# First prompt group's expert-key scoring: two-tile steps for the upper heads, no second pass over the peer weights, semaphore bases recounted

A Trainium2 kernel in raw Bass, reviewed for correctness before it was run.

## The reference

~~~python
import jax, jax.numpy as jnp
from jax import lax
import numpy as np
D_MODEL = 1024
BATCH = 1
SEQ = 1024
DEPTH = 1
DEC_BATCH = 8
DEC_SEQ = 8
PAST_LEN = 4096
PAGE_SIZE = 128
POOL_WINDOWS = (2, 4, 8, 16)
POOL_GROUPS = len(POOL_WINDOWS)
POOL_GROUP_DIM = D_MODEL // 8
POOL_DIM = POOL_GROUPS * POOL_GROUP_DIM
POOL_STATE = max(POOL_WINDOWS) - 1
N_HEADS = 8
QK_NOPE = 64
QK_ROPE = 32
QK_HEAD = QK_NOPE + QK_ROPE
V_HEAD = 64
Q_LORA = 384
KV_LORA = 256
ATTN_DIM = N_HEADS * V_HEAD
ROPE_THETA = 10000.0
SCALE = QK_HEAD ** -0.5
Q_BLOCK = 128
NEG = -1e30
N_BRANCH = 2
OFF_KV = Q_LORA
OFF_KR = OFF_KV + KV_LORA
OFF_POOL = OFF_KR + QK_ROPE
OFF_GATE = OFF_POOL + POOL_DIM
IN_COLS = OFF_GATE + N_BRANCH * D_MODEL
PEER_HEADS = 8
PEER_NKEYS = 128
PEER_EXPERTS = PEER_NKEYS * PEER_NKEYS
PEER_QDIM = 256
PEER_HALF = PEER_QDIM // 2
PEER_TOPK = 16
PEER_BLOCK = 128
EPS = 1e-6
kernel_name = 'pool_mla_peer_hybrid_step'
def rmsnorm(x, w):
    x32 = x.astype(jnp.float32)
    y = x32 * lax.rsqrt(jnp.mean(x32 * x32, axis=-1, keepdims=True) + EPS)
    return (y * w.astype(jnp.float32)).astype(x.dtype)
def rope(x, pos):
    half = QK_ROPE // 2
    inv_freq = ROPE_THETA ** (-jnp.arange(half, dtype=jnp.float32) / half)
    ang = pos.astype(jnp.float32)[:, None] * inv_freq[None, :]
    cos = jnp.cos(ang)[:, None, :]
    sin = jnp.sin(ang)[:, None, :]
    x32 = x.astype(jnp.float32)
    x1, x2 = x32[..., :half], x32[..., half:]
    return jnp.concatenate([x1 * cos - x2 * sin, x1 * sin + x2 * cos], axis=-1).astype(x.dtype)
def mixer_projections(xn, pos, p):
    proj = jnp.einsum('btd,de->bte', xn, p['w_in'])
    q_lat = proj[..., :OFF_KV]
    kv_lat = proj[..., OFF_KV:OFF_KR]
    k_rope = proj[..., OFF_KR:OFF_POOL]
    u_pool = proj[..., OFF_POOL:OFF_GATE]
    gates = proj[..., OFF_GATE:]
    q = jnp.einsum('btr,rhd->bthd', rmsnorm(q_lat, p['q_lat_norm_w']), p['w_q_up'])
    q = jnp.concatenate([q[..., :QK_NOPE], rope(q[..., QK_NOPE:], pos)], axis=-1)
    q = rmsnorm(q, p['q_norm_w'])
    c = rmsnorm(kv_lat, p['kv_lat_norm_w'])
    kr = rope(k_rope[:, :, None, :], pos)[:, :, 0, :]
    return q, c, kr, u_pool, gates
def mla_keys(c, kr, p):
    k_nope = jnp.einsum('btc,chd->bthd', c, p['w_uk'])
    kr_b = jnp.broadcast_to(kr[:, :, None, :], k_nope.shape[:-1] + (QK_ROPE,))
    return rmsnorm(jnp.concatenate([k_nope, kr_b], axis=-1), p['k_norm_w'])
def prompt_attention(q, c, kr, p):
    B, S = q.shape[:2]
    k = mla_keys(c, kr, p)
    v = jnp.einsum('btc,chd->bthd', c, p['w_uv'])
    key_pos = jnp.arange(S)
    def block(i):
        q_blk = lax.dynamic_slice_in_dim(q, i * Q_BLOCK, Q_BLOCK, axis=1)
        s = jnp.einsum('bqhd,bthd->bhqt', q_blk, k).astype(jnp.float32) * SCALE
        q_pos = i * Q_BLOCK + jnp.arange(Q_BLOCK)
        s = jnp.where(key_pos[None, :] <= q_pos[:, None], s, NEG)
        pr = jax.nn.softmax(s, axis=-1).astype(v.dtype)
        return jnp.einsum('bhqt,bthd->bqhd', pr, v)
    o = lax.map(block, jnp.arange(S // Q_BLOCK))
    return o.transpose(1, 0, 2, 3, 4).reshape(B, S, ATTN_DIM)
def online_update(m, l, acc, s, c):
    m_new = jnp.maximum(m, jnp.max(s, axis=-1))
    corr = jnp.exp(m - m_new)
    pr = jnp.exp(s - m_new[..., None])
    l_new = l * corr + jnp.sum(pr, axis=-1)
    acc_new = acc * corr[..., None] + jnp.einsum('bhqt,btc->bhqc', pr, c.astype(jnp.float32))
    return m_new, l_new, acc_new
def sample_attention(q, c_new, kr_new, ckv_pages, kr_pages, page_table, p):
    DB, Q = q.shape[:2]
    def page_step(carry, phys):
        m, l, acc = carry
        c_pg = ckv_pages[phys]
        k_pg = mla_keys(c_pg, kr_pages[phys], p)
        s = jnp.einsum('bqhd,bthd->bhqt', q, k_pg).astype(jnp.float32) * SCALE
        return online_update(m, l, acc, s, c_pg), None
    init = (jnp.full((DB, N_HEADS, Q), NEG, jnp.float32),
            jnp.zeros((DB, N_HEADS, Q), jnp.float32),
            jnp.zeros((DB, N_HEADS, Q, KV_LORA), jnp.float32))
    (m, l, acc), _ = lax.scan(page_step, init, page_table.T)
    k_new = mla_keys(c_new, kr_new, p)
    s = jnp.einsum('bqhd,bthd->bhqt', q, k_new).astype(jnp.float32) * SCALE
    s = jnp.where(jnp.tril(jnp.ones((Q, Q), bool)), s, NEG)
    m, l, acc = online_update(m, l, acc, s, c_new)
    lat = (acc / l[..., None]).astype(c_new.dtype)
    o = jnp.einsum('bhqc,chd->bqhd', lat, p['w_uv'])
    return o.reshape(DB, Q, ATTN_DIM)
def pool_mix(u_full, n_new, p):
    B, L = u_full.shape[:2]
    u32 = u_full.astype(jnp.float32)
    cs = jnp.concatenate([jnp.zeros_like(u32[:, :1]), jnp.cumsum(u32, axis=1)], axis=1)
    rows = np.arange(L - n_new, L)
    outs = []
    for g, w in enumerate(POOL_WINDOWS):
        lo_c, hi_c = g * POOL_GROUP_DIM, (g + 1) * POOL_GROUP_DIM
        hi = rows + 1
        lo = np.maximum(hi - w, 0)
        cnt = (hi - lo).astype(np.float32)
        mean = (cs[:, hi, lo_c:hi_c] - cs[:, lo, lo_c:hi_c]) / cnt[None, :, None]
        outs.append(mean - u32[:, rows, lo_c:hi_c])
    z = jnp.stack(outs, axis=2).astype(u_full.dtype)
    z = jnp.einsum('bngc,gcd->bngd', z, p['pool_lin_w']).reshape(B, n_new, POOL_DIM)
    return z * p['pool_scale']
def peer(xn, p):
    B, T, D = xn.shape
    n_tok = B * T
    xt = xn.reshape(n_tok, D)
    q = jnp.einsum('nd,de->ne', xt, p['peer_w_q']).reshape(n_tok, PEER_HEADS, 2, PEER_HALF)
    s = jnp.einsum('nhpd,hpkd->nhpk', q, p['peer_keys']).astype(jnp.float32)
    s_top, i_top = lax.top_k(s, PEER_TOPK)
    cand = (s_top[:, :, 0, :, None] + s_top[:, :, 1, None, :]).reshape(n_tok, PEER_HEADS, PEER_TOPK * PEER_TOPK)
    cand_id = (i_top[:, :, 0, :, None] * PEER_NKEYS + i_top[:, :, 1, None, :]).reshape(n_tok, PEER_HEADS, PEER_TOPK * PEER_TOPK)
    best, pos = lax.top_k(cand, PEER_TOPK)
    expert = jnp.take_along_axis(cand_id, pos, axis=-1)
    gate = jax.nn.softmax(best, axis=-1).astype(xn.dtype)
    n_pad = (-n_tok) % PEER_BLOCK
    nb = (n_tok + n_pad) // PEER_BLOCK
    xb = jnp.pad(xt, ((0, n_pad), (0, 0))).reshape(nb, PEER_BLOCK, D)
    eb = jnp.pad(expert.reshape(n_tok, -1), ((0, n_pad), (0, 0))).reshape(nb, PEER_BLOCK, PEER_HEADS * PEER_TOPK)
    gb = jnp.pad(gate.reshape(n_tok, -1), ((0, n_pad), (0, 0))).reshape(nb, PEER_BLOCK, PEER_HEADS * PEER_TOPK)
    def block(args):
        xk, ek, gk = args
        u = p['peer_u'][ek]
        v = p['peer_v'][ek]
        a = jax.nn.gelu(jnp.einsum('td,ted->te', xk, u))
        return jnp.einsum('te,ted->td', gk * a, v)
    out = lax.map(block, (xb, eb, gb)).reshape(nb * PEER_BLOCK, D)[:n_tok]
    return out.reshape(B, T, D)
def merge_and_channel_mix(x, attn, pool, gates, p):
    br_attn = jnp.einsum('bte,ed->btd', attn, p['w_attn_br'])
    br_pool = jnp.einsum('btc,cd->btd', pool, p['w_pool_br'])
    mixed = jax.nn.sigmoid(gates[..., :D_MODEL]) * br_attn + jax.nn.sigmoid(gates[..., D_MODEL:]) * br_pool
    h = x + jnp.einsum('btd,de->bte', mixed, p['w_out'])
    return h + peer(rmsnorm(h, p['norm2_w']), p)
def setup_inputs(seed: int = 0) -> dict:
    key = jax.random.key(seed)
    ks = jax.random.split(key, 32)
    n_pages = PAST_LEN // PAGE_SIZE
    n_used = DEC_BATCH * n_pages
    n_phys = n_used + n_used // 4
    nrm = lambda k, shape, s: jax.random.normal(k, shape, jnp.float32) * s
    gain = lambda k, n: 1.0 + nrm(k, (DEPTH, n), 0.05)
    page_table = jax.random.permutation(ks[5], n_phys)[:n_used].reshape(DEC_BATCH, n_pages).astype(jnp.int32)
    return {
        'x_prompt': nrm(ks[0], (BATCH, SEQ, D_MODEL), 1.0),
        'x_sample': nrm(ks[1], (DEC_BATCH, DEC_SEQ, D_MODEL), 1.0),
        'cache_ckv': nrm(ks[2], (DEPTH, n_phys, PAGE_SIZE, KV_LORA), 1.0),
        'cache_krope': nrm(ks[3], (DEPTH, n_phys, PAGE_SIZE, QK_ROPE), 1.0),
        'state_pool': nrm(ks[4], (DEPTH, DEC_BATCH, POOL_STATE, POOL_DIM), 1.0),
        'page_table': page_table,
        'norm1_w': gain(ks[6], D_MODEL),
        'w_in': nrm(ks[7], (DEPTH, D_MODEL, IN_COLS), D_MODEL ** -0.5),
        'q_lat_norm_w': gain(ks[8], Q_LORA),
        'w_q_up': nrm(ks[9], (DEPTH, Q_LORA, N_HEADS, QK_HEAD), Q_LORA ** -0.5),
        'kv_lat_norm_w': gain(ks[10], KV_LORA),
        'w_uk': nrm(ks[11], (DEPTH, KV_LORA, N_HEADS, QK_NOPE), KV_LORA ** -0.5),
        'w_uv': nrm(ks[12], (DEPTH, KV_LORA, N_HEADS, V_HEAD), KV_LORA ** -0.5),
        'q_norm_w': gain(ks[13], QK_HEAD),
        'k_norm_w': gain(ks[14], QK_HEAD),
        'w_attn_br': nrm(ks[15], (DEPTH, ATTN_DIM, D_MODEL), ATTN_DIM ** -0.5),
        'pool_lin_w': nrm(ks[16], (DEPTH, POOL_GROUPS, POOL_GROUP_DIM, POOL_GROUP_DIM), POOL_GROUP_DIM ** -0.5),
        'pool_scale': 1.0 + nrm(ks[17], (DEPTH, POOL_DIM), 0.1),
        'w_pool_br': nrm(ks[18], (DEPTH, POOL_DIM, D_MODEL), POOL_DIM ** -0.5),
        'w_out': nrm(ks[19], (DEPTH, D_MODEL, D_MODEL), D_MODEL ** -0.5),
        'norm2_w': gain(ks[20], D_MODEL),
        'peer_w_q': nrm(ks[21], (DEPTH, D_MODEL, PEER_HEADS * PEER_QDIM), D_MODEL ** -0.5),
        'peer_keys': nrm(ks[22], (DEPTH, PEER_HEADS, 2, PEER_NKEYS, PEER_HALF), PEER_HALF ** -0.5),
        'peer_u': nrm(ks[23], (DEPTH, PEER_EXPERTS, D_MODEL), D_MODEL ** -0.5),
        'peer_v': nrm(ks[24], (DEPTH, PEER_EXPERTS, D_MODEL), PEER_HEADS ** -0.5),
    }
def reference(x_prompt, x_sample, cache_ckv, cache_krope, state_pool, page_table,
              norm1_w, w_in, q_lat_norm_w, w_q_up, kv_lat_norm_w, w_uk, w_uv, q_norm_w, k_norm_w,
              w_attn_br, pool_lin_w, pool_scale, w_pool_br, w_out, norm2_w,
              peer_w_q, peer_keys, peer_u, peer_v):
    B, S = x_prompt.shape[:2]
    DB, Q = x_sample.shape[:2]
    pos_p = jnp.arange(S)
    pos_s = PAST_LEN + jnp.arange(Q)
    xp, xs = x_prompt, x_sample
    ckv_p, kr_p, pool_p, ckv_s, kr_s, pool_s = [], [], [], [], [], []
    for l in range(DEPTH):
        p = dict(norm1_w=norm1_w[l], w_in=w_in[l], q_lat_norm_w=q_lat_norm_w[l], w_q_up=w_q_up[l],
                 kv_lat_norm_w=kv_lat_norm_w[l], w_uk=w_uk[l], w_uv=w_uv[l], q_norm_w=q_norm_w[l],
                 k_norm_w=k_norm_w[l], w_attn_br=w_attn_br[l], pool_lin_w=pool_lin_w[l],
                 pool_scale=pool_scale[l], w_pool_br=w_pool_br[l], w_out=w_out[l], norm2_w=norm2_w[l],
                 peer_w_q=peer_w_q[l], peer_keys=peer_keys[l], peer_u=peer_u[l], peer_v=peer_v[l])
        q, c, kr, u_pool, gates = mixer_projections(rmsnorm(xp, p['norm1_w']), pos_p, p)
        attn = prompt_attention(q, c, kr, p)
        pool = pool_mix(u_pool, S, p)
        xp = merge_and_channel_mix(xp, attn, pool, gates, p)
        ckv_p.append(c)
        kr_p.append(kr)
        pool_p.append(u_pool[:, S - POOL_STATE:])
        q, c, kr, u_pool, gates = mixer_projections(rmsnorm(xs, p['norm1_w']), pos_s, p)
        attn = sample_attention(q, c, kr, cache_ckv[l], cache_krope[l], page_table, p)
        u_full = jnp.concatenate([state_pool[l].astype(u_pool.dtype), u_pool], axis=1)
        pool = pool_mix(u_full, Q, p)
        xs = merge_and_channel_mix(xs, attn, pool, gates, p)
        ckv_s.append(c)
        kr_s.append(kr)
        pool_s.append(u_full[:, -POOL_STATE:])
    return (xp, xs, jnp.stack(ckv_p), jnp.stack(kr_p), jnp.stack(pool_p),
            jnp.stack(ckv_s), jnp.stack(kr_s), jnp.stack(pool_s))
_drawn_inputs = setup_inputs
def setup_inputs(seed=0):
    import zlib
    import numpy as np
    out = dict(_drawn_inputs(seed))
    spreads = {}
    factors = {'cache_krope': 3.771, 'q_lat_norm_w': 6.219, 'q_norm_w': 5.526, 'k_norm_w': 5.947}
    for name, (base, spread) in spreads.items():
        noise = np.random.default_rng([zlib.crc32(name.encode()), seed]).standard_normal(out[name].shape)
        drawn = base * np.exp(spread * noise) if base else spread * noise
        out[name] = __import__('jax').numpy.asarray(drawn.astype(out[name].dtype))
    for name, factor in factors.items():
        out[name] = (out[name] * factor).astype(out[name].dtype)
    return out
~~~

## The kernel before

This version passed the check below.

Parts that the change does not touch are left out, as marked.

~~~python
from contextlib import ExitStack
import concourse.bass as bass
from concourse import mybir
F32 = mybir.dt.float32
U32 = mybir.dt.uint32
I32 = mybir.dt.int32
ALU = mybir.AluOpType
ACT = mybir.ActivationFunctionType
AX = mybir.AxisListType.X
ds = bass.ds
D, SEQ, DB, DQ = 1024, 1024, 8, 8
P = 128
KD = D // P
NS = DB * DQ
TOK = SEQ + NS
PT = SEQ // P
H, DN, DR, DH = 8, 64, 32, 96
QL, KL = 384, 256
G, STATE = 4, 15
PAD = 16
PAGE, NPAGES, NPHYS = 128, 32, 320
GP = 4
NK, TOPK = 128, 16
GROUPS = NPAGES // GP
PGW = KL + 1 + DR
NEXP = NK * NK
ROUTES = PT * H + H // 2
NU = ROUTES * TOPK
NEG = -1e30
LOWEST = -3.0e38
EPS = 1e-6
GELU_CUBE = 0.044715
RING = 10
VRING = 12
DIAGS = 3
LAG = 20
SLOTS = NU + LAG
PAGE_SLOTS = 7
SAMPLE_SLOTS = 6 + 20 + 4 * KD + 4 * H
KEY_AT = (1, 2, 3, 5, 6)
# ... lines 41 to 56 left out
GROUPS_OF = (2, 3, 3)
CONSTS = [("ident", P), ("ones", P), ("causal", P), ("page_mask", NS), ("iota16", TOPK), ("w1", KD), ("wq_lat", 3),
          ("wkv", 2), ("wqk", 2), ("q_norm", 2), ("k_norm", 2), ("pool_scale", G), ("half_scale", G), ("invcnt", G * PAD), ("eps", 1),
          ("stack", 32), ("pick_pair", 14), ("pick_quad", 12)]
CONST_COLS = sum(w for _, w in CONSTS)
SCRATCH = 4096
TOP = 52400 + (16384 - SCRATCH) // 4
N_IDS = ROUTES * TOPK
ROUTE_AT = TOP - 1600
LATE = ROUTE_AT - 2 * N_IDS
SPREAD = LATE - 6 * P
HALO = SPREAD - G * PAD
GROUP_WORDS = 20064
XREP = 0
def build(nc, I, O):
    with ExitStack() as ctx:
        ar = Arena(ctx.enter_context(nc.sbuf_tensor("arena", [P, TOP], F32)))
        const = ctx.enter_context(nc.sbuf_tensor("const", [P, CONST_COLS], F32))
# ... lines 75 to 79 left out
        for name, shape in (("new_rows", [NS, KL + DR]), ("s_dram", [ROUTES, P, 2 * NK]), ("h_dram", [TOK, D]), ("xn2_dram", [TOK, D]),
                            ("xns_dram", [P, KD, NS]), ("zls_dram", [P, G, NS]), ("qls_dram", [P, 2, H * NS]), ("qrs_dram", [DR, H * NS]),
                            ("kn_dram", [H * DN, SEQ]), ("kr_dram", [H * DR, SEQ]), ("vv_dram", [SEQ, H * DN])):
            env[name] = nc.dram_tensor(name, shape, F32, kind="Internal").ap()
        sem = lambda n: ctx.enter_context(nc.semaphore(n))
        ps = ctx.enter_context(nc.psum_tensor("ps", [P, 8, 512], F32))
# ... lines 86 to 109 left out
        @block.gpsimd
        def _(pool):
            main = Main("POOL", pool, ex.pool(pool))
            pg.clear(main, pr)
# ... lines 114 to 147 left out
LOAD_AT, EIGHT_AT, SIXTEEN_AT, PAIRS_AT, EXPERTS_AT = ({found_at(u) + late: u for u in range(4, ROUTES)} for late in (-4, 0, 2, 4, 7))
# ... lines 149 to 175 left out
    def to(self, slot):
        return self.eng
class Plan:
    def __init__(self, base, rate):
        self.base, self.t, self.rate, self.begin, self.end = base, base, rate, {}, {}
    def piece(self, name, us, lead=0):
        if self.base is None:
            return
        self.t += lead
        self.begin[name] = self.t
        self.t += us / self.rate
        self.end[name] = self.t
    def at(self, name, part=0.0):
        if self.base is None:
            return 0
        return int(self.begin[name] + part * (self.end[name] - self.begin[name]))
    def after(self, name, more=0):
        if self.base is None:
            return 0
        return int(self.end[name]) + 1 + more
def steps_before(i):
    return 16 * i + (16 if i else 0)
def stores_before(i):
    return 16 * i + (H if i else 0)
def peers_before(r, i):
    return 16 * ((6, 5, 5)[r] * i + ((3, 3, 2)[r] if i else 0))
class Group:
    def __init__(self, i, tile0, tiles, base, rate):
        self.i, self.tile0, self.tiles, self.base = i, tile0, tiles, base
        self.T, self.first, self.last = tiles * P, i == 0, tile0 + tiles == PT
        self.N = self.T + (NS if self.first else 0)
        self.col0 = tile0 * P
        self.units = [(h, t) for h in range(H) for t in range(tiles)]
        if self.first:
            self.steps = [(j, 0, 1) for j in range(2 * H)] + [(j, 1, 2) for j in range(H, 2 * H)] + [(j, 1, 2) for j in range(H)]
        else:
            self.steps = [(j, 0, tiles) for j in range(2 * H)]
        self.sets0, self.stores0 = steps_before(i), stores_before(i)
        self.unit0 = H * tile0
        mm, p = 0.9 * self.N / 512, Plan(base, rate)
        mt = 0.9 * self.T / 512
        self.p = p
        p.piece("sum_x", 8 * mm, 1)
        for j in range(11):
            if j == 4:
                p.piece("sum_q", 3 * mm)
            if j == 7:
                p.piece("sum_kv", 2 * mm)
            p.piece(f"chunk{j}", 8 * mm, 2 if j == 0 else 0)
        for u in range(4):
            p.piece(f"k{u}", 3 * mm, 0.3 if u >= 2 else 0)
        p.piece("pick_k", 2 * mm, 0.5)
        for t in range(tiles):
            p.piece(f"v{t}", 1.8)
        for s in range(6):
            p.piece(f"sk{s}", mm, 0.2 if s >= 2 else 0)
# ... lines 232 to 259 left out
class Prompt:
# ... lines 261 to 378 left out
    def norm2(self):
        return self.buf(18496, D)
    def xn2T(self, g):
        return self.buf(3072, KD, g.T)
    def p_ring(self, s):
        return self.buf((12288, 13440, 18496)[s], 9, P)
    def p_item(self, g, j):
        if not g.first:
            return self.p_ring(j % 3)
        word = self.ex.u_at + 9 * P * j if j < 7 else self.ex.spare + 9 * P * (j - 7)
        return self.ar.at(word, P, 9, P)
    def qb(self, g, s):
        return self.buf(14592 + 384 * s, g.T)
    def score_rows(self, g, s):
        return self.buf(9216 + 768 * s, g.tiles, 2, NK)
    def cols(self, g):
# ... lines 395 to 417 left out
    def begin(self, main, g):
# ... lines 419 to 424 left out
        else:
            sp.wait_ge(self.rows_stored, 32 * g.tile0)
            sp.wait_ge(self.tp_done, g.tile0)
            sp.dma_start(self.xnT(g), I["xT"][:, :, cols]).then_inc(self.x_in, 16)
# ... lines 429 to 439 left out
    def load_item(self, sp, g, j):
        I = self.I
        src = (I["w_front"][j] if j < 11 else I["w_uk"] if j == 11 else I["w_uv"] if j == 12 else I["w_qu"][j - 13] if j < 17 else I["pool_lin"])
        width = 1024 if j < 13 else 768 if j < 17 else 512
        sp.dma_start(self.slot(j % 3)[:, 0:width], src).then_inc(self.w_in[j % 3], 16)
    def load_weights(self, main, g):
        for j in range(3, 14):
# ... lines 447 to 455 left out
    def keep(self, main, g):
        O, T = self.O, g.T
# ... lines 458 to 584 left out
    def keep_rows(self, main, g):
        env = self.env
        for t in range(g.tiles):
# ... lines 588 to 590 left out
            sp.wait_ge(self.h_out, tile + 1)
            sp.dma_start(env["h_dram"][dst, :], self.x_row(t)).then_inc(self.rows_stored, 16)
            sp.wait_ge(self.xn2_done, tile + 1)
            sp.dma_start(env["xn2_dram"][dst, :], self.xn2(t)).then_inc(self.rows_stored, 16)
            if t == 0:
                sp.wait_ge(self.h_done, g.tile0 + g.tiles)
                for j in range(2):
                    self.load_peer(sp, g, j)
        self.load_peer(sp, g, 2)
        sp = main.to(g.at("s0"))
        sp.wait_ge(self.rows_stored, 32 * (g.tile0 + g.tiles))
    def load_peer(self, sp, g, j):
        sp.dma_start(self.p_item(g, j), self.I["w_peer"][j]).then_inc(self.p_in[j % 3], 16)
    def store_scores(self, sp, g, x):
        by_unit = self.env["s_dram"][0:PT * 8].rearrange("(t u) p c -> t u p c", u=8)
        j, lo, hi = g.steps[2 * x]
        i, m = j // 2 % 4, j // 8
        sp.wait_ge(self.k_out, g.sets0 + 2 * x + 2)
        for q in range(4):
            dst = by_unit[g.tile0 + lo:g.tile0 + hi, 4 * m + q, 32 * i:32 * i + 32, :].rearrange("t p c -> p t c")
            src = self.score_rows(g, x % 2)[32 * q:32 * q + 32, 0:hi - lo]
            sp.dma_start(dst, src.rearrange("p t s k -> p t (s k)")).then_inc(self.stored[x % 2], 16)
    def load_again(self, sp, j):
        sp.dma_start(self.p_ring(j % 3), self.I["w_peer"][j]).then_inc(self.p_in[j % 3], 16)
    def keep_first(self, main, g, following):
        sp, env = main.to(0), self.env
        for t in range(g.tiles):
            dst = slice(t * P, (t + 1) * P)
            sp.wait_ge(self.h_out, t + 1)
            sp.dma_start(env["h_dram"][dst, :], self.x_row(t)).then_inc(self.rows_stored, 16)
            sp.wait_ge(self.xn2_done, t + 1)
            sp.dma_start(env["xn2_dram"][dst, :], self.xn2(t)).then_inc(self.rows_stored, 16)
            if t == 0:
                sp.wait_ge(self.rows_stored, 32)
                for j in range(4):
                    for i in range(4):
                        sp.dma_start(self.ex.xrep[j][32 * i:32 * i + 32, :], env["xn2_dram"][32 * j:32 * j + 32, :]).then_inc(self.ex.x0_in, 16)
        sp.wait_ge(self.q_done, 1)
        for j in range(3):
            self.load_again(sp, j)
        self.begin(main, following)
        for x in range(4, 16):
            for again, step in {12: [(3, 25)], 13: [(4, 26), (5, 27)], 14: [(6, 28), (7, 29)]}.get(x, []):
                sp.wait_ge(self.k_done, step)
                self.load_again(sp, again)
            self.store_scores(sp, g, x)
        for b in range(2):
            sp.wait_ge(self.stored[b], 16 * stores_before(1))
    def keep_scores(self, main, g):
        for h in range(H):
            for s in range(2):
                j = 2 * h + s + 3
                if j < 2 * H:
                    sp = main.to(g.after(f"s{j - 2}"))
                    sp.wait_ge(self.k_done, g.sets0 + j - 2)
                    self.load_peer(sp, g, j)
            sp = main.to(g.after(f"s{2 * h + 2}" if h + 1 < H else "s_end"))
            self.store_scores(sp, g, h)
            if h == 3:
                sp = main.to(g.after("s8", 1))
                for b in range(2):
                    sp.wait_ge(self.stored[b], 16 * g.stores0 + 128)
        sp = main.to(g.after("s_end", 1))
        for b in range(2):
            sp.wait_ge(self.stored[b], 16 * (g.stores0 + 16))
    def tensor(self, main, g):
# ... lines 657 to 679 left out
    def quarter_gates(self, g, n=1):
        if g.first:
            for _ in range(n):
                next(self.gates)
    def pe_sum(self, pe, g, bank, n, lo, start, stop):
        sq = self.sq(g)
        for k in range(n):
            last = self.nc.tensor.matmul(self.ps[:, bank, 0:g.N], self.C["ones"], sq[:, lo + k, :], start=start and k == 0, stop=stop and k == n - 1)
        last.then_inc(self.ss_done, 1)
    def pe_project(self, main, g):
# ... lines 690 to 698 left out
        for j in range(11):
# ... lines 700 to 709 left out
            item = 18 * i + j
            pe.wait_ge(self.w_in[item % 3], 16 * (item // 3 + 1))
            w = self.slot(j % 3).rearrange("p (k c) -> p k c", k=KD)
            bank = ps[:, 2 + j % 2 if j < 9 else j - 3, 0:N]
# ... lines 714 to 754 left out
    def pe_heads(self, main, g):
        t, ps, i, N, T = self.nc.tensor, self.ps, g.i, g.N, g.T
        qlat, cT = self.qlat(g), self.cT(g)
        for u in range(4):
            pe = main.to(g.at(f"k{u}"))
            if u == 0:
                item = 18 * i + 11
                pe.wait_ge(self.w_in[item % 3], 16 * (item // 3 + 1))
                pe.wait_ge(self.lat_done, 5 * i + 5)
                pe.wait_ge(self.chunk_out, 9 * i + 9)
# ... lines 765 to 775 left out
        for n in range(g.tiles):
            pe, tile = main.to(g.at(f"v{n}")), g.tile0 + n
            if n == 0:
                item = 18 * i + 12
                pe.wait_ge(self.w_in[item % 3], 16 * (item // 3 + 1))
                pe.wait_ge(self.up_out, 8 * i + 4)
            elif n >= 2:
# ... lines 783 to 793 left out
        for u in range(6):
            pe = main.to(g.at(f"q{u}"))
            j = 13 + (u // 2 if u < 4 else u - 2)
            item = 18 * i + j
            pe.wait_ge(self.w_in[item % 3], 16 * (item // 3 + 1))
            w = self.slot(j % 3)[:, 0:768].rearrange("p (a k c) -> p a k c", a=2, k=3)
            if u == 0:
# ... lines 801 to 817 left out
        for c in range(G):
            pe = main.to(g.at(f"lin{c}"))
            if c == 0:
                item = 18 * i + 17
                pe.wait_ge(self.w_in[item % 3], 16 * (item // 3 + 1))
                pe.wait_ge(self.up_out, 8 * i + 8)
            elif c >= 2:
# ... lines 825 to 840 left out
    def pe_attention(self, main, g):
# ... lines 842 to 844 left out
        def scores(pe, u):
# ... lines 846 to 856 left out
            S = ps[:, 2 + 2 * (u % 2):4 + 2 * (u % 2), :].rearrange("p a b -> p (a b)")
# ... lines 858 to 927 left out
    def pe_merge(self, main, g):
# ... lines 929 to 933 left out
        for d in range(KD):
# ... lines 935 to 946 left out
            if d:
                pe.wait_ge(self.mix_done, KD * i + d)
            for a, src in enumerate((attnT, zl)):
                for k in range(4):
                    main.to(g.at(f"branch{d}", (a * 4 + k) / 8))
                    last = t.matmul(ps[:, 6 + a, 0:T], ring[:, 16 + 4 * a + k, :], src[:, k, 0:T], start=k == 0, stop=k == 3)
            last.then_inc(self.branch_done, 1)
    def turn_rows(self, pe, g, q):
# ... lines 955 to 973 left out
    def pe_out(self, main, g):
# ... lines 975 to 977 left out
        t, ps, i, mixed = self.nc.tensor, self.ps, g.i, self.mixed(g)
        for k in range(KD):
            pe = main.to(g.at(f"out{k}"))
            if k == 0:
                pe.wait_ge(self.mix_done, KD * i + KD)
            if k in (0, 2, 5):
                pe.wait_ge(self.wout_in[(0, 0, 1, 1, 1, 2)[k]], (32 if k == 0 else 48) * (i + 1))
            for q in range(g.tiles):
                main.to(g.at(f"out{k}", q / g.tiles))
                for c in range(2):
                    last = t.matmul(ps[:, 2 + 2 * q + c, :], mixed[:, k, q * P:(q + 1) * P], self.w_out(g, k)[:, c * 512:(c + 1) * 512],
                                    start=k == 0, stop=k == KD - 1)
                if k == KD - 1:
                    last.then_inc(self.h_done, 1)
        for q in range(g.tiles):
            self.turn_rows(main.to(g.at(f"tp{q}")), g, q)
    def key_bank(self, g, e):
        return (6 if g.first else 4) + e % 2
    def pe_scores(self, main, g):
        t, ps = self.nc.tensor, self.ps
        xn2T = self.xn2T(g)
        def item(e):
            j = g.steps[e][0]
            return self.p_ring(j % 3) if g.first and e >= 3 * H else self.p_item(g, j)
        def keys(pe, e):
            j, lo, hi = g.steps[e]
            n = g.sets0 + e
            pe.wait_ge(self.q_out, n + 1)
            if e >= 2:
                pe.wait_ge(self.k_out, n - 1)
            for q in range(lo, hi):
                last = t.matmul(ps[:, self.key_bank(g, e), q * P:(q + 1) * P], self.qb(g, e % 2)[:, q * P:(q + 1) * P], item(e)[:, 8, :],
                                start=True, stop=True)
            last.then_inc(self.k_done, 1)
        for e, (j, lo, hi) in enumerate(g.steps):
            n = g.sets0 + e
            pe = main.to(g.at(f"s{e}"))
            if g.first and e == 6:
                self.turn_rows(pe, g, 1)
            if g.first and e in (0, 2 * H):
                pe.wait_ge(self.tp_out, 1 if e == 0 else 2)
            elif e == 0:
                pe.wait_ge(self.tp_out, g.tile0 + g.tiles)
            if e >= 2:
                pe.wait_ge(self.q_out, n - 1)
            if not g.first:
                pe.wait_ge(self.p_in[j % 3], peers_before(j % 3, g.i) + 16 * (j // 3 + 1))
            elif e == 0:
                for r in range(3):
                    pe.wait_ge(self.p_in[r], 16 * (6, 5, 5)[r])
            elif e >= 3 * H:
                pe.wait_ge(self.p_in[j % 3], 16 * ((6, 5, 5)[j % 3] + j // 3 + 1))
            for k in range(KD):
                pe = main.to(g.at(f"s{e}", k / (KD + 1)))
                last = t.matmul(ps[:, 2 + e % 2, lo * P:hi * P], item(e)[:, k, :], xn2T[:, k, lo * P:hi * P], start=k == 0, stop=k == KD - 1)
            last.then_inc(self.q_done, 1)
            if e:
                keys(main.to(g.at(f"s{e}", KD / (KD + 1))), e - 1)
        keys(main.to(g.at("s_end")), len(g.steps) - 1)
    def scalar(self, main, g):
        self.act_project(main, g)
        self.act_heads(main, g)
        self.act_attention(main, g)
        self.act_merge(main, g)
        self.act_out(main, g)
        self.act_scores(main, g)
    def act_project(self, main, g):
        s, ps, i, N = self.nc.scalar, self.ps, g.i, g.N
        xnT, sq, qlat, cT, uP = self.xnT(g), self.sq(g), self.qlat(g), self.cT(g), self.uP(g)
        act = main.to(g.at("sum_x") - 1)
        act.wait_ge(self.x_in, self.x_need(g))
        need(act, self.k_done, g.sets0)
        for half in range(2):
            if half:
                act.wait_ge(self.ss_done, 4 * i + 1)
            s.activation(sq[:, :, :], xnT[:, 4 * half:4 * half + 4, :], ACT.Square).then_inc(self.sq_done, 1)
# ... lines 1054 to 1058 left out
        for j in range(9):
# ... lines 1060 to 1062 left out
            if j < 3:
                sq_step = s.activation(sq[:, j, :], bank, ACT.Square)
                if j == 2:
                    sq_step.then_inc(self.sq_done, 1)
                s.activation(qlat[:, j, :], bank, ACT.Copy).then_inc(self.chunk_out, 1)
            elif j < 5:
                if j == 3:
                    act.wait_ge(self.ss_done, 4 * i + 3)
                sq_step = s.activation(sq[:, j - 3, :], bank, ACT.Square)
                if j == 4:
                    sq_step.then_inc(self.sq_done, 1)
                s.activation(cT[:, j - 3, :], bank, ACT.Copy).then_inc(self.chunk_out, 1)
            else:
                s.activation(uP[:, j - 5, PAD:], bank, ACT.Copy).then_inc(self.chunk_out, 1)
            if j == 4:
                s.activation(self.rr(g, 1), ps[:, 5, 0:N], ACT.Sqrt, bias=self.C["eps"], scale=1.0 / QL).then_inc(self.std_done, 1)
# ... lines 1079 to 1082 left out
    def act_heads(self, main, g):
        s, ps, i, N, T = self.nc.scalar, self.ps, g.i, g.N, g.T
        sq, raw = self.sq(g), self.raw(g)
        def square(act, u, src, rows=P):
            if u == 0:
                act.wait_ge(self.ss_done, 4 * i + 4)
            elif u >= 2:
                act.wait_ge(self.picked, 11 * i + u - 1)
            s.activation(sq[0:rows, u % 2, :], src, ACT.Square).then_inc(self.squared, 1)
        for u in range(4):
            act, bank = main.to(g.after(f"k{u}")), ps[:, 2 + u % 2, 0:N]
            act.wait_ge(self.up_done, 10 * i + u + 1)
            square(act, u, bank)
            s.activation(raw[:, u, :], bank, ACT.Copy).then_inc(self.up_out, 1)
        act.wait_ge(self.kr_out, i + 1)
        square(act, 4, self.krT(g)[0:DR], DR)
# ... lines 1099 to 1102 left out
        for n in range(g.tiles):
            act, tile = main.to(g.after(f"v{n}")), g.tile0 + n
            act.wait_ge(self.v_done, tile + 1)
            need(act, self.v_stored[tile % 2], self.v_need(tile % 2, tile))
            s.activation(self.v_stage(tile % 2), ps[:, 2 + n % 2, :], ACT.Copy).then_inc(self.v_out, 1)
        if g.first:
            act.wait_ge(self.sample_done, 1)
            s.activation(self.rows[0:NS, 0:KL], ps[0:NS, 5, 0:KL], ACT.Copy).then_inc(self.sample_out, 1)
            s.activation(self.rows[0:NS, KL:KL + DR], ps[0:NS, 5, KL:KL + DR], ACT.Copy).then_inc(self.sample_out, 1)
        for u in range(4):
            act, bank = main.to(g.after(f"q{u}")), ps[:, 2 + u % 2, 0:N]
            act.wait_ge(self.up_done, 10 * i + 5 + u)
            square(act, 5 + u, bank)
            if u == 0:
                act.wait_ge(self.head_out, 12 * i + 6)
            s.activation(raw[:, u, :], bank, ACT.Copy).then_inc(self.up_out, 1)
        for c in range(2):
            act = main.to(g.after(f"q{4 + c}"))
# ... lines 1121 to 1125 left out
        for c in range(G):
            act = main.to(g.after(f"lin{c}"))
            act.wait_ge(self.lin_done, 4 * i + c + 1)
            if c == 0:
                act.wait_ge(self.rotated, 2 * i + 2)
            s.activation(self.zl(g)[:, c, :], ps[:, 2 + c % 2, 0:N], ACT.Copy, scale=self.C["half_scale"][:, c:c + 1]).then_inc(self.zl_done, 1)
        if g.first:
            self.early_tanh(act, g, 0)
            s.drain()
            s.activation(self.zls, self.zl(g)[:, :, T:], ACT.Copy).then_inc(self.sample_out, 1)
            self.early_tanh(act, g, 1)
            act.wait_ge(self.sample_done, 2)
# ... lines 1138 to 1144 left out
    def act_attention(self, main, g):
        s, ps, i = self.nc.scalar, self.ps, g.i
        st, n = self.stats(), len(g.units)
        def exps(u):
# ... lines 1149 to 1153 left out
            S = ps[:, 2 + 2 * (u % 2):4 + 2 * (u % 2), :].rearrange("p a b -> p (a b)")
            s.activation(self.pr(u % 2)[:, 0:width], S[:, 0:width], ACT.Exp, bias=st[:, u % 2:u % 2 + 1],
                         accum_out=st[:, 4 + u % 4:5 + u % 4]).then_inc(self.exp_done, 1)
        def copied(u, part):
# ... lines 1158 to 1160 left out
            need(act, self.pv_done, g.unit0 + u)
            s.activation(self.prT()[:, lo:hi], ps[:, 6, 0:hi - lo], ACT.Copy).then_inc(self.t_out, 1)
        act = main.to(g.at("a0") + 1)
        if g.first:
# ... lines 1165 to 1178 left out
        for q in range(g.tiles):
            act = main.to(g.after(f"at{q}"))
            act.wait_ge(self.at_done, g.tile0 + q + 1)
            s.activation(self.attnT(g)[:, :, q * P:(q + 1) * P], ps[:, 2 + q % 2, :].rearrange("p (k t) -> p k t", k=4), ACT.Copy,
                         scale=0.5).then_inc(self.at_out, 1)
    def early_tanh(self, act, g, d):
# ... lines 1185 to 1203 left out
    def copy_rows(self, act, g, q):
        act.wait_ge(self.tp_done, g.tile0 + q + 1)
        self.nc.scalar.activation(self.xn2T(g)[:, :, q * P:(q + 1) * P], self.ps[:, 2 + 2 * q:4 + 2 * q, :].rearrange("p a (b c) -> p (a b) c", b=4),
                                  ACT.Copy).then_inc(self.tp_out, 1)
    def act_out(self, main, g):
        if g.first:
# ... lines 1210 to 1218 left out
    def act_scores(self, main, g):
        s, ps = self.nc.scalar, self.ps
        for e, (j, lo, hi) in enumerate(g.steps):
            n = g.sets0 + e
            act = main.to(g.after(f"s{e}") - 1)
            if g.first and e == 6:
                self.copy_rows(act, g, 1)
            act.wait_ge(self.q_done, n + 1)
            if e >= 2:
                act.wait_ge(self.k_done, n - 1)
            s.activation(self.qb(g, e % 2)[:, lo * P:hi * P], ps[:, 2 + e % 2, lo * P:hi * P], ACT.Copy).then_inc(self.q_out, 1)
            if g.first and e:
                self.copy_scores(act, g, e - 1)
            if g.first and e in (13, 17, 21, 25):
                self.rt.softmax(act, (13, 17, 21, 25).index(e))
        if g.first:
            self.copy_scores(act, g, len(g.steps) - 1)
    def copy_scores(self, act, g, e):
        s, (j, lo, hi), x = self.nc.scalar, g.steps[e], e // 2
        act.wait_ge(self.k_done, e + 1)
        src = self.ps[:, self.key_bank(g, e), lo * P:hi * P]
        if e < H:
            i = j // 2
            for q in range(4):
                last = s.activation(self.rt.first[q][32 * i:32 * i + 32, j % 2, :], src[32 * q:32 * q + 32, :], ACT.Copy)
        else:
            if e == H:
                act.wait_ge(self.rows_stored, 32)
            if e % 2 == 0 and x >= 6:
                act.wait_ge(self.stored[x % 2], 64 * (x // 2 - 2))
            last = s.activation(self.score_rows(g, x % 2)[:, 0, e % 2, :], src, ACT.Copy)
        last.then_inc(self.k_out, 1)
    def vector(self, main, g):
        self.dve_project(main, g)
        self.dve_heads(main, g)
        self.dve_attention(main, g)
        self.dve_merge(main, g)
        self.dve_out(main, g)
        self.dve_scores(main, g)
    def rotate(self, g, a, b, out, done):
        v, rot = self.nc.vector, [self.rot(g, s) for s in range(2)]
        v.tensor_tensor(rot[0], a, self.tab(g, 0), ALU.mult)
        v.tensor_tensor(rot[1], b, self.tab(g, 1), ALU.mult)
        v.drain()
        v.tensor_tensor(out, rot[0], rot[1], ALU.add)
        v.drain().then_inc(done, 1)
    def dve_project(self, main, g):
        v, ps, i, N = self.nc.vector, self.ps, g.i, g.N
        xnT, qlat, cT = self.xnT(g), self.qlat(g), self.cT(g)
        mul = ALU.mult
        dve = main.to(g.after("sum_x", 1))
        if g.first:
# ... lines 1271 to 1376 left out
    def dve_attention(self, main, g):
        v, ps, st, n = self.nc.vector, self.ps, self.stats(), len(g.units)
        def maxima(u):
            dve.wait_ge(self.s_done, g.unit0 + u + 1)
            width = (g.tile0 + g.units[u][1] + 1) * P
            S = ps[:, 2 + 2 * (u % 2):4 + 2 * (u % 2), :].rearrange("p a b -> p (a b)")
# ... lines 1383 to 1441 left out
    def dve_scores(self, main, g):
# ... lines 1443 to 1451 left out
        for e, (j, lo, hi) in enumerate(g.steps):
            n, x = g.sets0 + e, e // 2
            dve = main.to(g.after(f"s{e + 1}" if e + 1 < len(g.steps) else "s_end"))
            dve.wait_ge(self.k_done, n + 1)
            if e == 0:
                dve.wait_ge(self.rows_stored, 32 * (g.tile0 + g.tiles))
            if e % 2 == 0:
                dve.wait_ge(self.stored[x % 2], 16 * g.stores0 + 64 * (x // 2))
            v.tensor_copy(self.score_rows(g, x % 2)[:, 0:hi - lo, e % 2, :],
                          ps[:, self.key_bank(g, e), lo * P:hi * P].rearrange("p (t k) -> p t k", t=hi - lo)).then_inc(self.k_out, 1)
def by_batch(ap, h):
    return ap.rearrange("p (b h q) -> p h b q", b=DB, h=H)[:, h, :, :]
# ... lines 1464 to 1545 left out
class Experts:
    XBUF = 5
# ... lines 1548 to 1584 left out
    @classmethod
    def place(cls, k):
        w = cls.width(k)
        t, c, r = k // 128, k % 128 // 16, k % 16
        n, per = 16 // w, TOPK * w // 16
        return t, c // per, r // n, c % per * n + r % n
    @classmethod
    def column(cls, t, m, j, s):
        return (t * 8 + m * (4 if t < PT else 2) + j) * TOPK + s
    def gather(self, ring, slot, col, table, done):
        self.nc.gpsimd.indirect_dma_start(out=ring[:, slot, :], out_offset=None, in_=self.I[table],
                                          in_offset=bass.IndirectOffsetOnAxis(ap=self.ids[:, col:col + 1], axis=0)).then_inc(done[slot], 16)
    def gather_v(self, q):
        w = self.width(q)
        t, r = q // 128, q % 128 // w
        self.gather(self.v_ring, q % VRING, self.column(t, r // TOPK, q % w, r % TOPK), "peer_v", self.v_in)
    def pool(self, pool):
        for k in range(SLOTS):
            if k < NU:
                col = self.column(*self.place(k))
                if k == 0:
                    pool.wait_ge(self.sets_used, H)
                if col % TOPK == 0:
                    pool.wait_ge(self.rt.done, col // TOPK + 1)
                if k == 10:
                    pool.wait_ge(self.sets_used, 3 * H)
                    for q in range(VRING):
                        if q % 4 < 3:
                            self.gather_v(q)
                    pool.wait_ge(self.rt.done, 4)
                    for q in range(3, VRING, 4):
                        self.gather_v(q)
                need(pool, self.u_used, k - RING + 1)
                self.gather(self.u_ring, k % RING, col, "peer_u", self.u_in)
            q = k - LAG
            if VRING <= q < NU:
                pool.wait_ge(self.v_used[(q - VRING) % self.width(q - VRING)], self.v_count[q - VRING])
                self.gather_v(q)
            yield
    def sync(self, sp):
        for k in range(SLOTS):
            if k in LOAD_AT:
                self.rt.load(sp, LOAD_AT[k])
# ... lines 1628 to 1668 left out
    def replicate(self, act, jg):
# ... lines 1670 to 1674 left out
        for i in range(4):
            last = self.nc.scalar.activation(self.xrep[jg % self.XBUF][32 * i:32 * i + 32, :], self.rows[32 * j:32 * j + 32, :], ACT.Copy)
        last.then_inc(self.x_set, 1)
    def scalar(self, act):
# ... lines 1679 to 1766 left out
class Pages:
    PPB = NPAGES + 1
# ... lines 1769 to 1840 left out
    def clear(self, main, prompt):
        g, pool = self.nc.gpsimd, main.to(self.first - 6)
        pool.wait_ge(prompt.k_out, steps_before(len(GROUPS_OF)))
        for b in range(2):
            pool.wait_ge(prompt.stored[b], 16 * stores_before(len(GROUPS_OF)))
        g.memset(self.new_page, 0.0)
        g.drain()
# ... lines 1848 to 2077 left out
class Sample:
# ... lines 2079 to 2117 left out
    def sync(self, main):
# ... lines 2119 to 2129 left out
        for s in range(2):
            sp.dma_start(self.pring[s], self.I["w_peer"][s]).then_inc(self.p_in[s], 16)
        for d in range(2, KD):
            sp = main.to(self.AT + 4 + 4 * (d - 1))
# ... lines 2134 to 2137 left out
        for part, lo, hi in self.wout_parts:
            sp.dma_start(part, self.I["w_out"][:, lo:hi, :]).then_inc(self.wout_in, 16)
        sp = main.to(self.AT + 6 + 4 * KD + 10)
        sp.wait_ge(self.h_out, 1)
        sp.dma_start(env["h_dram"][SEQ:SEQ + NS, :], self.x[0:NS]).then_inc(self.rows_stored, 16)
        sp.wait_ge(self.xn_done, 1)
        sp.dma_start(env["xn2_dram"][SEQ:SEQ + NS, :], self.xn[0:NS]).then_inc(self.rows_stored, 16)
        for h in range(H):
            sp = main.to(self.AT + 19 + 4 * KD + 4 * h + 4)
            if h + 1 < H:
                for s in range(2):
                    sp.wait_ge(self.k_done, self.s0 + 2 * h + s + 1)
                    sp.dma_start(self.pring[s], self.I["w_peer"][2 * h + 2 + s]).then_inc(self.p_in[s], 16)
            sp.wait_ge(self.k_out, self.s0 + h + 1)
            i, m = h % 4, h // 4
            for j in range(2):
                sp.dma_start(env["s_dram"][PT * 8 + 2 * m + j, 32 * i:32 * i + 32, :], self.out[32 * j:32 * j + 32, h % 2, :]).then_inc(self.stored[h % 2], 16)
        sp.wait_ge(self.rows_stored, self.rows0 + 32)
        for b in range(2):
            sp.wait_ge(self.stored[b], self.stored0 + H // 2 * 32)
    def tensor(self, main):
# ... lines 2159 to 2198 left out
        for h in range(H):
            for s in range(2):
                pe = main.to(self.AT + 19 + 4 * KD + 4 * h + 2 * s)
                pe.wait_ge(self.p_in[s], self.p0[s] + 16 * (h + 1))
                if h:
                    pe.wait_ge(self.q_out, self.s0 + 2 * h + s - 1)
                for k in range(KD):
                    last = t.matmul(ps[:, 6 + s, 0:NS], self.pring[s][:, k, :], self.xn2T[:, k, :], start=k == 0, stop=k == KD - 1)
                last.then_inc(self.q_done, 1)
                pe = main.to(self.AT + 19 + 4 * KD + 4 * h + 2 * s + 1)
                pe.wait_ge(self.q_out, self.s0 + 2 * h + s + 1)
                if h >= 2:
                    pe.wait_ge(self.k_out, self.s0 + h - 1)
                t.matmul(ps[0:NS, 2 + h % 2, s * P:(s + 1) * P], self.qb[:, s, :], self.pring[s][:, 8, :], start=True, stop=True).then_inc(self.k_done, 1)
    def scalar(self, main):
        s, ps = self.nc.scalar, self.ps
        act = main.to(self.AT + 2)
        act.wait_ge(self.uv_done, H)
        s.activation(self.attnT, ps[:, 6, 0:4 * NS].rearrange("p (a b) -> p a b", a=4), ACT.Copy, scale=0.5).then_inc(self.at_out, 1)
        for d in range(KD):
            act = main.to(self.AT + 4 + 4 * d + 2)
# ... lines 2220 to 2229 left out
        act.wait_ge(self.t_done, 1)
        s.activation(self.xn2T.rearrange("p a b -> p (a b)"), ps[:, 4, :], ACT.Copy).then_inc(self.t_out, 1)
        for h in range(H):
            for i in range(2):
                act = main.to(self.AT + 19 + 4 * KD + 4 * h + 2 * i + 1)
                act.wait_ge(self.q_done, self.s0 + 2 * h + i + 1)
                if h:
                    act.wait_ge(self.k_done, self.s0 + 2 * h + i - 1)
                s.activation(self.qb[:, i, :], ps[:, 6 + i, 0:NS], ACT.Copy).then_inc(self.q_out, 1)
    def vector(self, main):
        v, ps = self.nc.vector, self.ps
# ... lines 2241 to 2257 left out
        for h in range(H):
            dve = main.to(self.AT + 19 + 4 * KD + 4 * h + 4)
            dve.wait_ge(self.k_done, self.s0 + 2 * h + 2)
            if h >= 2:
                dve.wait_ge(self.stored[h % 2], self.stored0 + 32 * (h // 2))
            v.tensor_copy(self.out[0:NS, h % 2, :], ps[0:NS, 2 + h % 2, 0:2 * P]).then_inc(self.k_out, 1)
_OUTS = {"y_prompt": (SEQ, D), "y_sample": (NS, D), "ckvT": (P, 2, TOK), "kropeT": (DR, TOK),
         "poolT": (P, G, STATE), "poolsT": (P, G, DB, STATE)}
def constants():
# ... lines 2267 to 2276 left out
    pos = np.concatenate([np.arange(SEQ), 4096 + np.tile(np.arange(DQ), DB)]).astype(np.float32)
    freq = np.float32(10000.0) ** (-np.arange(half, dtype=np.float32) / np.float32(half))
    ang = (pos[None, :] * freq[:, None]).astype(np.float32)
    cos = np.tile(np.concatenate([np.cos(ang)] * 2), (4, 1)).astype(np.float32)
    sin = np.tile(np.concatenate([-np.sin(ang), np.sin(ang)]), (4, 1)).astype(np.float32)
    return dict(ident=ident, causal=causal, page_mask=page_mask, iota16=np.tile(np.arange(TOPK), (P, 1)),
                invcnt=np.tile(inv.reshape(1, -1), (P, 1)), stack=np.tile(np.eye(32), (4, 1)),
                pick_pair=np.arange(14)[None, :] == 6 + np.arange(P)[:, None] // DN,
                pick_quad=np.arange(12)[None, :] == 4 + np.arange(P)[:, None] // DR), cos, sin
def kernel(**inp):
# ... lines 2287 to 2289 left out
    A = {k: np.asarray(v) for k, v in inp.items()}
# ... lines 2291 to 2300 left out
    front = np.concatenate([win[:, 0:o_kr], win[:, o_pool:o_gate], np.tile(kr, (1, 4)), np.tile(kr[:, swap], (1, 4))], axis=1)
# ... lines 2302 to 2309 left out
    by_rows = [np.stack([np.tile(A[n][0][0:DN], 2), np.tile(A[n][0][DN:], 4)], axis=1) for n in ("q_norm_w", "k_norm_w")]
# ... lines 2311 to 2320 left out
    arrays = {
# ... lines 2322 to 2328 left out
        "w_merge": merge_w, "w_out": chunked(A["w_out"][0]), "norm2": np.tile(A["norm2_w"], (P, 1)), "w_peer": peer_w,
# ... lines 2330 to 2333 left out
    for name, a in arrays.items():
        a = np.ascontiguousarray(a)
        feed["in_" + name] = a
        ins[name] = nc.dram_tensor("in_" + name, a.shape, mybir.dt.from_np(a.dtype), kind="ExternalInput").ap()
    outs = {name: nc.dram_tensor("out_" + name, shape, F32, kind="ExternalOutput").ap() for name, shape in _OUTS.items()}
# ... lines 2339 to 2349 left out
~~~

## The change

The first group has two tiles and used to score them in 32 one-tile steps, which forced peer items 0 to 7 to be loaded a second time. The new order scores items 0 to 7 for tile 0, items 0 to 7 for tile 1, and then items 8 to 15 for both tiles at once. That makes 24 steps, removes `load_again` with its traffic and waits, and keeps every item resident until its last use. The step, store and peer-load bases, the row-store wait and the gather gate are recounted to match.

~~~diff
--- before.py
+++ after.py
@@ -193,22 +193,22 @@
         if self.base is None:
             return 0
         return int(self.end[name]) + 1 + more
 def steps_before(i):
-    return 16 * i + (16 if i else 0)
+    return 16 * i + (H if i else 0)
 def stores_before(i):
-    return 16 * i + (H if i else 0)
+    return 16 * i
 def peers_before(r, i):
-    return 16 * ((6, 5, 5)[r] * i + ((3, 3, 2)[r] if i else 0))
+    return 16 * (6, 5, 5)[r] * i
 class Group:
     def __init__(self, i, tile0, tiles, base, rate):
         self.i, self.tile0, self.tiles, self.base = i, tile0, tiles, base
         self.T, self.first, self.last = tiles * P, i == 0, tile0 + tiles == PT
         self.N = self.T + (NS if self.first else 0)
         self.col0 = tile0 * P
         self.units = [(h, t) for h in range(H) for t in range(tiles)]
         if self.first:
-            self.steps = [(j, 0, 1) for j in range(2 * H)] + [(j, 1, 2) for j in range(H, 2 * H)] + [(j, 1, 2) for j in range(H)]
+            self.steps = [(j, 0, 1) for j in range(H)] + [(j, 1, tiles) for j in range(H)] + [(j, 0, tiles) for j in range(H, 2 * H)]
         else:
             self.steps = [(j, 0, tiles) for j in range(2 * H)]
         self.sets0, self.stores0 = steps_before(i), stores_before(i)
         self.unit0 = H * tile0
@@ -609,10 +609,8 @@
         for q in range(4):
             dst = by_unit[g.tile0 + lo:g.tile0 + hi, 4 * m + q, 32 * i:32 * i + 32, :].rearrange("t p c -> p t c")
             src = self.score_rows(g, x % 2)[32 * q:32 * q + 32, 0:hi - lo]
             sp.dma_start(dst, src.rearrange("p t s k -> p t (s k)")).then_inc(self.stored[x % 2], 16)
-    def load_again(self, sp, j):
-        sp.dma_start(self.p_ring(j % 3), self.I["w_peer"][j]).then_inc(self.p_in[j % 3], 16)
     def keep_first(self, main, g, following):
         sp, env = main.to(0), self.env
         for t in range(g.tiles):
             dst = slice(t * P, (t + 1) * P)
@@ -624,16 +622,10 @@
                 sp.wait_ge(self.rows_stored, 32)
                 for j in range(4):
                     for i in range(4):
                         sp.dma_start(self.ex.xrep[j][32 * i:32 * i + 32, :], env["xn2_dram"][32 * j:32 * j + 32, :]).then_inc(self.ex.x0_in, 16)
-        sp.wait_ge(self.q_done, 1)
-        for j in range(3):
-            self.load_again(sp, j)
         self.begin(main, following)
-        for x in range(4, 16):
-            for again, step in {12: [(3, 25)], 13: [(4, 26), (5, 27)], 14: [(6, 28), (7, 29)]}.get(x, []):
-                sp.wait_ge(self.k_done, step)
-                self.load_again(sp, again)
+        for x in range(4, 12):
             self.store_scores(sp, g, x)
         for b in range(2):
             sp.wait_ge(self.stored[b], 16 * stores_before(1))
     def keep_scores(self, main, g):
@@ -995,27 +987,24 @@
         return (6 if g.first else 4) + e % 2
     def pe_scores(self, main, g):
         t, ps = self.nc.tensor, self.ps
         xn2T = self.xn2T(g)
-        def item(e):
-            j = g.steps[e][0]
-            return self.p_ring(j % 3) if g.first and e >= 3 * H else self.p_item(g, j)
         def keys(pe, e):
             j, lo, hi = g.steps[e]
             n = g.sets0 + e
             pe.wait_ge(self.q_out, n + 1)
             if e >= 2:
                 pe.wait_ge(self.k_out, n - 1)
             for q in range(lo, hi):
-                last = t.matmul(ps[:, self.key_bank(g, e), q * P:(q + 1) * P], self.qb(g, e % 2)[:, q * P:(q + 1) * P], item(e)[:, 8, :],
+                last = t.matmul(ps[:, self.key_bank(g, e), q * P:(q + 1) * P], self.qb(g, e % 2)[:, q * P:(q + 1) * P], self.p_item(g, j)[:, 8, :],
                                 start=True, stop=True)
             last.then_inc(self.k_done, 1)
         for e, (j, lo, hi) in enumerate(g.steps):
             n = g.sets0 + e
             pe = main.to(g.at(f"s{e}"))
             if g.first and e == 6:
                 self.turn_rows(pe, g, 1)
-            if g.first and e in (0, 2 * H):
+            if g.first and e in (0, 8):
                 pe.wait_ge(self.tp_out, 1 if e == 0 else 2)
             elif e == 0:
                 pe.wait_ge(self.tp_out, g.tile0 + g.tiles)
             if e >= 2:
@@ -1024,13 +1013,11 @@
                 pe.wait_ge(self.p_in[j % 3], peers_before(j % 3, g.i) + 16 * (j // 3 + 1))
             elif e == 0:
                 for r in range(3):
                     pe.wait_ge(self.p_in[r], 16 * (6, 5, 5)[r])
-            elif e >= 3 * H:
-                pe.wait_ge(self.p_in[j % 3], 16 * ((6, 5, 5)[j % 3] + j // 3 + 1))
             for k in range(KD):
                 pe = main.to(g.at(f"s{e}", k / (KD + 1)))
-                last = t.matmul(ps[:, 2 + e % 2, lo * P:hi * P], item(e)[:, k, :], xn2T[:, k, lo * P:hi * P], start=k == 0, stop=k == KD - 1)
+                last = t.matmul(ps[:, 2 + e % 2, lo * P:hi * P], self.p_item(g, j)[:, k, :], xn2T[:, k, lo * P:hi * P], start=k == 0, stop=k == KD - 1)
             last.then_inc(self.q_done, 1)
             if e:
                 keys(main.to(g.at(f"s{e}", KD / (KD + 1))), e - 1)
         keys(main.to(g.at("s_end")), len(g.steps) - 1)
@@ -1241,13 +1228,13 @@
             i = j // 2
             for q in range(4):
                 last = s.activation(self.rt.first[q][32 * i:32 * i + 32, j % 2, :], src[32 * q:32 * q + 32, :], ACT.Copy)
         else:
-            if e == H:
-                act.wait_ge(self.rows_stored, 32)
+            if e in (H, 2 * H):
+                act.wait_ge(self.rows_stored, 32 if e == H else 64)
             if e % 2 == 0 and x >= 6:
                 act.wait_ge(self.stored[x % 2], 64 * (x // 2 - 2))
-            last = s.activation(self.score_rows(g, x % 2)[:, 0, e % 2, :], src, ACT.Copy)
+            last = s.activation(self.score_rows(g, x % 2)[:, 0:hi - lo, e % 2, :], src.rearrange("p (t k) -> p t k", t=hi - lo), ACT.Copy)
         last.then_inc(self.k_out, 1)
     def vector(self, main, g):
         self.dve_project(main, g)
         self.dve_heads(main, g)
@@ -1602,9 +1589,9 @@
         for k in range(SLOTS):
             if k < NU:
                 col = self.column(*self.place(k))
                 if k == 0:
-                    pool.wait_ge(self.sets_used, H)
+                    pool.wait_ge(self.sets_used, 2 * H)
                 if col % TOPK == 0:
                     pool.wait_ge(self.rt.done, col // TOPK + 1)
                 if k == 10:
                     pool.wait_ge(self.sets_used, 3 * H)
~~~

## The check

The check is the build for the chip, then a run in the instruction-level simulator with its race detector on. The run must end, and the outputs must be finite and agree with the reference within bounds. The ways it can end:

A. it passes
B. a data race: two accesses to the same memory (SBUF, PSUM or DRAM) that nothing orders, a PSUM bank conflict among them
C. a semaphore race: a wait that different increments can meet, or an increment or clear that is not ordered with a wait and can change what the wait sees
D. deadlock or hang: instructions wait on each other for ever, whether the build finds the cycle, the simulator stops, or the run times out
E. NaN or inf turns up in an output or on the way
F. wrong values: finite, but they differ from the reference by more than the check allows
G. a read of memory that was never written or still holds another tile's data, or an access out of bounds
H. the build refuses the kernel: no space, an operand or instruction that the hardware rules do not allow, or a check of the builder such as low-precision accumulation
I. the chip stops the program with an error

## The review, before the run

**Counts behind the bases.** `g.steps` for the first group now has 8+8+8 = 24 entries, with `e` running 0 to 23.
- `steps_before(1)` = 16+8 = 24 matches the new number of `q_done`, `q_out`, `k_done` and `k_out` increments.
- `for x in range(4, 12)` makes 8 stores, 4 per parity, each of 4 DMAs. That is 16 DMAs per parity, as `stores_before(1)` says.
- Peer items are loaded once, 6/5/5 per ring, as `peers_before` says.
- Sample bases such as `self.s0` are not shown. They are safe if they use these helpers.

**Peer items against the gather rings.** `sets_used` is taken to be the key-step count; its definition is not shown. Items 0 to 7 are last read at step 15, so `wait_ge(self.sets_used, 2 * H)` protects the u ring. Items 8 to 15 end at step 23, so the existing `3 * H` at `k == 10` still covers them.

**score_rows.** The first group now writes two tile rows. Slot 0 covers words 9216–9728 and slot 1 covers 9984–10496.
- The new wait on `rows_stored` 64 at `e == 2 * H` covers tile 1's rows. SP waits for 32 before issuing tile 1, so the two thresholds cannot be confused.
- Reuse waits are 64 at x = 6, 7, 128 at x = 8, 9 and 192 at x = 10, 11. Each equals the earlier stores of that parity.

**PSUM banks.** Queries use banks 2 and 3, keys use 6 and 7. `q_out` n-1 and `k_out` n-1 order reuse at distance two. A 256-column step fits in one 512-word fp32 bank. Each key matmul is its own start/stop group on separate columns, so no accumulation is disturbed.

**Second tile's transpose.** `turn_rows` and `copy_rows` for tile 1 stay at `e == 6`. The first use of tile 1 is step 8, where PE waits for `tp_out` 2. There is no cycle.

**Dropped `q_done` 1 wait before `begin`.** For the following group, `begin` waits for `tp_done` 2. PE issues that after six query steps, so the xnT load stays ordered.

**Routing calls tied to step numbers.** This place deserves the least trust. `act_scores` still has
`if g.first and e in (13, 17, 21, 25): self.rt.softmax(act, (13, 17, 21, 25).index(e))`.
The old loop had 32 steps, so all four numbers occurred. The new loop ends at `e = 23`, so 13, 17 and 21 emit softmaxes 0, 1 and 2, and 25 is never reached. The tail after the loop only calls `copy_scores`. The Experts schedule covers `for u in range(4, ROUTES)`, so the visible code gives unit 3 no other softmax.

Unit 3 is a live route. Scores for units 0 to 3 go into `rt.first[q]`, q = 0 to 3. The gather loop needs all four: it waits `self.rt.done, col // TOPK + 1`, and at `k == 10` explicitly `pool.wait_ge(self.rt.done, 4)`.

The body of `softmax` is not shown. Any consumer of its result on another engine must be ordered after it, most likely by a wait for its increment. If DVE waits for the fourth softmax before finishing unit 3, it stops there. `rt.done` then stays at 3 and GpSimd stops too.

A later softmax is unlikely to supply the missing count. Softmax 4 needs unit 4's top-k, which comes later in the same in-order DVE stream. If `rt.done` does not depend on softmax, the consumer of the gates would still be one count short. It would hang, or less likely read unwritten gates.

**Numerics and layout.** The destination units in `store_scores` are right: step 8 gives m = 0 on tile 1, step 16 gives m = 1 on tiles 0 and 1. The rearranged source has the same form the three-tile groups use.

Chances: A 4%, B 4%, C 2%, D 80%, E 2%, F 3%, G 4%, H 1%, I 0%.

Forecast: D

## The result

The version deadlocked.

~~~text
DeadlockException: Deadlock detected!
simulate(): machine quiescent with 47 timeline(s) still parked — deadlock:
  core 0 I-13875: parked on SemWait { wait: SyncWait { sync_type: semaphore, id: 155, ant_name: Some("a_chunk_done"), wait_mode: sem_ge_imm, wait_value: Some(12), wait_reg: None }, receive_overhead_ns: 8 }
  core 0 I-13876: parked on DeviceAcquire { device: Engine { engine: Activation, component: WAIT_STAGE }, role: OTHER, parts: DeviceParts { mask: 65535, mode: 0 } }
  core 0 I-13878: parked on DeviceAcquire { device: Engine { engine: Activation, component: WAIT_STAGE }, role: OTHER, parts: DeviceParts { mask: 65535, mode: 0 } }
  core 0 I-13879: parked on DeviceAcquire { device: Engine { engine: Activation, component: WAIT_STAGE }, role: OTHER, parts: DeviceParts { mask: 65535, mode: 0 } }
  core 0 I-13881: parked on DeviceAcquire { device: Engine { engine: Activation, component: WAIT_STAGE }, role: OTHER, parts: DeviceParts { mask: 65535, mode: 0 } }
  core 0 I-13882: parked on DeviceAcquire { device: Engine { engine: Activation, component: WAIT_STAGE }, role: OTHER, parts: DeviceParts { mask: 65535, mode: 0 } }
  core 0 I-13884: parked on DeviceAcquire { device: Engine { engine: Activation, component: WAIT_STAGE }, role: OTHER, parts: DeviceParts { mask: 65535, mode: 0 } }
  core 0 I-20019: parked on DeviceAcquire { device: Engine { engine: PE, component: WAIT_STAGE }, role: OTHER, parts: DeviceParts { mask: 65535, mode: 0 } }
  core 0 I-20019: parked on SemWait { wait: SyncWait { sync_type: semaphore, id: 154, ant_name: Some("a_xn_done"), wait_mode: sem_ge_imm, wait_value: Some(9), wait_reg: None }, receive_overhead_ns: 29 }
  core 0 I-20021: parked on DeviceAcquire { device: Engine { engine: PE, component: WAIT_STAGE }, role: OTHER, parts: DeviceParts { mask: 65535, mode: 0 } }
  core 0 I-20023: parked on DeviceAcquire { device: Engine { engine: PE, component: WAIT_STAGE }, role: OTHER, parts: DeviceParts { mask: 65535, mode: 0 } }
  core 0 I-20025: parked on DeviceAcquire { device: Engine { engine: PE, component: WAIT_STAGE }, role: OTHER, parts: DeviceParts { mask: 65535, mode: 0 } }
  core 0 I-20027: parked on DeviceAcquire { device: Engine { engine: PE, component: WAIT_STAGE }, role: OTHER, parts: DeviceParts { mask: 65535, mode: 0 } }
  core 0 I-20029: parked on DeviceAcquire { device: Engine { engine: PE, component: WAIT_STAGE }, role: OTHER, parts: DeviceParts { mask: 65535, mode: 0 } }
  core 0 I-20031: parked on DeviceAcquire { device: Engine { engine: PE, component: WAIT_STAGE }, role: OTHER, parts: DeviceParts { mask: 65535, mode: 0 } }
[cut]
~~~

## The repair

A later version passed the same check. Against the failing version:

~~~diff
--- before.py
+++ after.py
@@ -1210,20 +1210,20 @@
             act = main.to(g.after(f"s{e}") - 1)
             if g.first and e == 6:
                 self.copy_rows(act, g, 1)
             act.wait_ge(self.q_done, n + 1)
             if e >= 2:
                 act.wait_ge(self.k_done, n - 1)
             s.activation(self.qb(g, e % 2)[:, lo * P:hi * P], ps[:, 2 + e % 2, lo * P:hi * P], ACT.Copy).then_inc(self.q_out, 1)
             if g.first and e:
                 self.copy_scores(act, g, e - 1)
-            if g.first and e in (13, 17, 21, 25):
-                self.rt.softmax(act, (13, 17, 21, 25).index(e))
+            if g.first and e in (13, 16, 18, 20):
+                self.rt.softmax(act, (13, 16, 18, 20).index(e))
         if g.first:
             self.copy_scores(act, g, len(g.steps) - 1)
     def copy_scores(self, act, g, e):
         s, (j, lo, hi), x = self.nc.scalar, g.steps[e], e // 2
         act.wait_ge(self.k_done, e + 1)
         src = self.ps[:, self.key_bank(g, e), lo * P:hi * P]
         if e < H:
             i = j // 2
             for q in range(4):
~~~

## Why

**The fault.** The change shortens the first group's step list and leaves a hook tied to the old step numbers:

`if g.first and e in (13, 17, 21, 25):`
`self.rt.softmax(act, (13, 17, 21, 25).index(e))`

Before the change `g.steps` had 16+8+8 = 32 entries, so `e` ran from 0 to 31 and all four numbers occurred. Now it has 8+8+8 = 24, so `e` ends at 23. The hook emits softmaxes 0, 1 and 2; the fourth, at 25, is never built. Nothing refuses this, because a number in a membership test that the index never reaches is silent.

**Code order.** On ScalarE, `act_scores` of the first group comes before `act_project` of the second. On VectorE, `dve_scores` of the first group likewise comes before `dve_project` of the second. On PE, the second group's chunks are taken to follow the first group's score steps; the body of `tensor` is left out.

**The message.**
- ScalarE is parked on `a_chunk_done` at 12. `pe_project` makes 11 chunks per group (`for j in range(11)`), so 12 fits the first chunk of the second group. The wait line itself is left out. ScalarE has therefore left the first group's `act_scores`, and the calls at 13, 17 and 21 did not hold it.
- PE is parked on `a_xn_done` at 9. With `KD` = 8 per group, 9 fits the first normalised piece of the second group, which PE needs before that chunk.
- So ScalarE waits for PE's chunk, and PE waits for the normalised input. Its producer is taken to be VectorE in `dve_project`, whose body is left out.

That VectorE work stands after all of the first group's VectorE work. The reading that fits is that VectorE is still earlier in its stream, waiting for the fourth softmax or for something that depends on it. No later ScalarE instruction can help, because ScalarE is already held behind PE.

**The repair.** It changes two lines and nothing else:

`if g.first and e in (13, 16, 18, 20):`
`self.rt.softmax(act, (13, 16, 18, 20).index(e))`

All four numbers lie in 0 to 23, so all four softmaxes are emitted. This is a cure: it restores the missing producer, removes no wait, and the version passes the whole check, outputs included. What removes the fault is the last number becoming reachable. ScalarE passed the calls at 17 and 21 in the failing run, so moving those two was not needed to get ScalarE past them. A tuple ending in 23, with 17 and 21 kept, was not run.

**Unrelated lines.** The repair leaves the rest of the change as it was: `steps_before`, `stores_before`, `peers_before`, the new step list, the two-row `score_rows` copy, the `rows_stored` wait of 64, the removal of `load_again` and `pool.wait_ge(self.sets_used, 2 * H)`. They are in the version that passed.

**Not settled.** The printed part of the message shows no VectorE or GpSimd entry, and the body of `softmax` and its consumers are left out. The exact wait on which VectorE stood, and whether `rt.done` stayed at 3, cannot be read from the evidence.

## On a chip

Yes: the missing softmax is absent from the program itself, so a wait that depends on it is never met on silicon either. The page "Debugging Trainium Hangs" of the Trainium skill lists unsatisfiable semaphore waits among the usual causes of a kernel hang, which ends as an execution timeout. No chip run is shown.

## The review in hindsight

The review was right in cause and letter. The deciding step was to hold the unchanged hook against the new trip count: "The new loop ends at `e = 23`, so 13, 17 and 21 emit softmaxes 0, 1 and 2, and 25 is never reached." It then showed that unit 3 is a live route through `pool.wait_ge(self.rt.done, 4)`, and argued that a later softmax was unlikely to stand in for the missing one.

It marked the body of `softmax` as not shown and made the VectorE wait conditional. The run agrees as far as it is printed: PE lacks the second group's normalised input, which fits VectorE being held up. The predicted stop of `rt.done` at 3 is neither confirmed nor denied by the printed entries.

Its clearances of the recounted bases, the peer items, the score rows and the banks are borne out, since the passing version keeps those lines.

## What to carry to other kernels

When a change shortens or reorders a loop, search for every literal trip number tested against its index, including in functions of other engines that the diff does not touch. Check that each number still occurs, and count how many times the guarded call is emitted against the waits that depend on it. An unreachable number in a membership test raises no build error. In the deadlock message, the visible waiters may sit a whole phase after the missing producer, so work back through each engine's program order.
